# A change to a kernel

A Trainium2 kernel in Tile for eight cores. Each change is traced through the code before it is run; then its result is given, and at the end why.

## The inputs

From the reference program:

~~~python
D_MODEL = 1024
BATCH = 1
SEQ = 1024
DEPTH = 1
ATT_GROUPS = ((128, 1), (512, 4), (2048, 16))
ATT_HEADS_PER_GROUP = 4
ATT_HEADS = ATT_HEADS_PER_GROUP * len(ATT_GROUPS)
ATT_HEAD_DIM = 128
ATT_BLOCK = 128
ATT_W = ATT_HEADS * ATT_HEAD_DIM
ATT_OUT_W = ATT_HEADS_PER_GROUP * ATT_HEAD_DIM
RET_HEADS = 4
RET_QK_DIM = D_MODEL // RET_HEADS
RET_V_DIM = 2 * D_MODEL // RET_HEADS
RET_QK_W = RET_HEADS * RET_QK_DIM
RET_V_W = RET_HEADS * RET_V_DIM
RET_CHUNK = 128
D_FF = 4 * D_MODEL
IN_SPLITS = (ATT_W, ATT_W, ATT_W, RET_QK_W, RET_QK_W, RET_V_W, RET_V_W, D_MODEL, D_MODEL)
IN_W = sum(IN_SPLITS)
EPS = 1e-6
kernel_name = 'hybrid_dilated_attention_retention_block'
_drawn_inputs = setup_float32
def setup_float32(seed: int = 0) -> dict:
    key = jax.random.key(0)
    ks = jax.random.split(key, 14)
    def nrm(k, shape, scale):
        return scale * jax.random.normal(k, shape, jnp.float32)
    return {
        'x': nrm(ks[0], (BATCH, SEQ, D_MODEL), 1.0),
        'norm1_g': 1.0 + nrm(ks[1], (DEPTH, D_MODEL), 0.02),
        'w_in': nrm(ks[2], (DEPTH, D_MODEL, IN_W), D_MODEL ** -0.5),
        'q_norm_g': 1.0 + nrm(ks[3], (DEPTH, ATT_HEADS, ATT_HEAD_DIM), 0.02),
        'k_norm_g': 1.0 + nrm(ks[4], (DEPTH, ATT_HEADS, ATT_HEAD_DIM), 0.02),
        'ret_gn_g': 1.0 + nrm(ks[5], (DEPTH, RET_V_W), 0.02),
        'ret_gn_b': nrm(ks[6], (DEPTH, RET_V_W), 0.02),
        'w_proj_a': nrm(ks[7], (DEPTH, ATT_OUT_W, D_MODEL), ATT_OUT_W ** -0.5),
        'w_proj_b': nrm(ks[8], (DEPTH, RET_V_W, D_MODEL), RET_V_W ** -0.5),
        'w_out': nrm(ks[9], (DEPTH, D_MODEL, D_MODEL), D_MODEL ** -0.5),
        'norm2_g': 1.0 + nrm(ks[10], (DEPTH, D_MODEL), 0.02),
        'w_up': nrm(ks[11], (DEPTH, D_MODEL, D_FF), D_MODEL ** -0.5),
        'w_down': nrm(ks[12], (DEPTH, D_FF, D_MODEL), D_FF ** -0.5),
    }
def setup_float32(seed=0):
    import zlib
    import numpy as np
    out = dict(_drawn_inputs(seed))
    spreads = {}
    factors = {'norm1_g': 3.518,
     'q_norm_g': 8.0,
     'k_norm_g': 8.0,
     'ret_gn_g': 8.0,
     'ret_gn_b': 8.0,
     'norm2_g': 11.417}
    for name, (base, spread) in spreads.items():
        noise = np.random.default_rng([zlib.crc32(name.encode()), seed]).standard_normal(out[name].shape)
        drawn = base * np.exp(spread * noise) if base else spread * noise
        out[name] = jnp.asarray(drawn.astype(out[name].dtype))
    for name, factor in factors.items():
        out[name] = (out[name] * factor).astype(out[name].dtype)
    return out
def setup_inputs():
    return {k: jnp.asarray(v).astype(jnp.bfloat16) for k, v in setup_float32(0).items()}
~~~

## The kernel

This version passes the check below.

~~~python
import numpy as np
import ml_dtypes
import concourse.bass as bass
from concourse import mybir
BF = mybir.dt.bfloat16
F32 = mybir.dt.float32
ALU = mybir.AluOpType
ACT = mybir.ActivationFunctionType
EPS = 1e-6
P = 128
NEG = -1.0e30
MANUAL = {mybir.EngineType.PE}
LNEXP = "natural_log_exp_and_others"
GROUPS = [list(range(8))]
def input_shard_spec():
    return {"x": (None, ("core_a", "core_b", "hbm"), None)}
def _att_bias():
    i = np.arange(128)[:, None].astype(np.float64)
    j = np.arange(128)[None, :].astype(np.float64)
    out = np.zeros((4, 128, 3, 256), np.float32)
    for p in range(4):
        for g, dil in enumerate((1, 4, 16)):
            slope = 2.0 ** (-8.0 * (g * 4 + p + 1) / 12.0)
            for kb in range(2):
                d = i - j + (128 if kb == 0 else 0)
                if g < 2:
                    ok = (d >= 0) & (d <= 128)
                    b = -slope * d * dil
                else:
                    ok = (d >= 0) & (d % 4 == 0)
                    b = -slope * d * 4
                out[p, :, g, kb * 128:(kb + 1) * 128] = np.where(ok, b, NEG)
    return out.reshape(4, 128, 768)
def _ret_table():
    b = np.arange(128)[:, None].astype(np.float64)
    c = np.arange(1024)[None, :].astype(np.float64)
    out = np.zeros((4, 128, 1024), np.float64)
    for p in range(4):
        lg = np.log(1.0 - 2.0 ** (-5.0 - p))
        d = c - b
        out[p] = np.where(d >= 0, np.exp(lg * np.maximum(d, 0.0)), 0.0) / 16.0
    return out.astype(ml_dtypes.bfloat16)
def _consts():
    eye = np.eye(128, dtype=np.float32)
    E = np.zeros((128, 4, 224), np.float32)
    for r in range(4):
        for i in range(r, 128, 4):
            E[i, r, 96 + (i - r) // 4] = 1.0
    H = np.zeros((128, 516), np.float32)
    for l in range(128):
        H[l, 4 * l + 3] = 1.0
    return np.concatenate([eye, E.reshape(128, 896), H], axis=1).astype(ml_dtypes.bfloat16)
def kernel(tc, ins, outs):
    nc = tc.nc
    out = outs[0]
    x = ins["x"][0]
    w_in = ins["w_in"][0].rearrange("(k p) c -> p k c", p=P)
    wproja = ins["w_proj_a"][0].rearrange("(k p) c -> p k c", p=P)
    wprojb = ins["w_proj_b"][0].rearrange("(k p) c -> p k c", p=P)
    wout_d = ins["w_out"][0].rearrange("(k p) c -> p k c", p=P)
    wup_d = ins["w_up"][0].rearrange("(k p) c -> p k c", p=P)
    wdn_d = ins["w_down"][0].rearrange("(k p) c -> p k c", p=P)
    c_bias = nc.inline_tensor(_att_bias(), name="c_bias")
    c_ret = nc.inline_tensor(_ret_table(), name="c_ret")
    c_mat = nc.inline_tensor(_consts(), name="c_mat")
    pid = nc.partition_id()
    odd = pid % 2
    spid = nc.sync.partition_id()
    pair = nc.sync.snap(spid // 2, min_val=0, max_val=3)
    s_odd = nc.sync.snap(spid % 2, min_val=0, max_val=1)
    s_even = nc.sync.snap(1 - s_odd, min_val=0, max_val=1)
    o_pair = nc.sync.snap(pair & (s_odd * 3), min_val=0, max_val=3)
    e_pair = nc.sync.snap(pair & (s_even * 3), min_val=0, max_val=3)
    vec, act, pe, pool, sp = nc.vector, nc.scalar, nc.tensor, nc.gpsimd, nc.sync
    def bank(ps, tag, dtype=F32, name=None):
        n = 512 if dtype == F32 else 1024
        return ps.tile([P, n], dtype, tag=tag, name=name or tag)
    with tc.sbuf_pool(name="base", bufs=1, side="left") as base, \
            tc.sbuf_pool(name="wlate", bufs=1, side="left") as wl:
        ident = base.tile([P, 128], BF, name="ident")
        ones = base.tile([P, 128], BF, name="ones")
        sr = base.tile([P, 16, 512], BF, name="sr")
        send = sr[:, 0:8, :]
        recv = sr[:, 8:16, :]
        gat = sr[:].rearrange("p (r a) f -> p r (a f)", a=2)
        pre = tc.sbuf_pool(name="pre", bufs=1, side="right")
        pre_ = pre.__enter__()
        x_own = pre_.tile([P, 1024], BF, name="x_own")
        xT_own = base.tile([P, 8, 128], BF, name="xT_own")
        xg_own = base.tile([P, 8, 128], BF, name="xg_own")
        prow = base.tile([16, 128], BF, name="prow")
        pcol = base.tile([P, 16], F32, name="pcol")
        g2T = base.tile([P, 8, 128], BF, name="g2T")
        epst = base.tile([P, 1], F32, name="epst")
        sp.dma_start(out=x_own[:], in_=x)
        act.dma_start(out=ident[:], in_=c_mat[:, 0:128])
        for i, nm in enumerate(("norm1_g", "norm2_g")):
            act.dma_start(out=prow[8 * i:8 * i + 8, :], in_=ins[nm][0].rearrange("(k p) -> k p", p=P))
        vec.memset(ones[:], 1.0)
        vec.memset(epst[:], EPS)
        act.preload_act_table_set(LNEXP)
        wout = wl.tile([P, 8, 1024], BF, name="wout")
        XT = wl.tile([P, 16, 512], BF, name="XT")
        W3 = wl.tile([P, 24, 512], BF, name="W3")
        wup0 = wl.tile([P, 8, 512], BF, name="wup0")
        wup = [wup0[:], W3[:, 0:8, :], W3[:, 8:16, :], W3[:, 16:24, :], XT[:, 0:8, :], XT[:, 8:16, :]]
        xg_all = XT[:].rearrange("p (r a) b -> p r (a b)", a=2)
        xT = XT[:].rearrange("p (r a) (k t) -> p r (a k) t", a=2, k=4)
        wsl = W3[:].rearrange("p a b -> p (a b)").rearrange("p (s k c) -> p s k c", s=12, k=8)
        ret_cols = [(4608 + 128 * i, 256) for i in range(2)] + [(5632 + 128 * i, 256) for i in range(2)] \
            + [(8704 + 128 * i, 512) for i in range(4)] + [(6656 + 128 * i, 512) for i in range(4)]
        att_cols = [(1536 * (n % 2) + 512 * (n // 2), 128) for n in range(6)] + [(10752 + 128 * i, 256) for i in range(2)] \
            + [(8704 + 384, 512)] + [(3072 + 512 * g, 128) for g in range(3)]
        qrow = base.tile([6, 128], BF, name="qrow")
        def load_qk_norm():
            for m, nm in ((0, "q_norm_g"), (1, "k_norm_g")):
                sp.dma_start(out=qrow[3 * m:3 * m + 3, :],
                             in_=ins[nm][0].rearrange("(g h) d -> g h d", h=4)[:, bass.ds(pair, 1), :].rearrange("g h d -> (g h) d"))
        def load_slice(i):
            (ra, rs_), (aa, as_) = ret_cols[i], att_cols[i]
            col = (s_even * ra + e_pair * rs_ + s_odd * aa + o_pair * as_).with_bounds(max_val=12672)
            return sp.dma_start(out=wsl[:, i, :, :], in_=w_in[:, :, bass.ds(col, 128)])
        load_qk_norm()
        for i in range(2):
            load_slice(i)
        def load_up(i):
            sp.dma_start(out=wup[i], in_=wup_d[:, :, i * 512:(i + 1) * 512])
        def prefetch():
            sp.dma_start(out=wgb[:], in_=w_in[:, :, 11776:12800])
            sp.dma_start(out=wpa[:], in_=wproja)
            sp.dma_start(out=wpb[:, 0:8, :], in_=wprojb[:, 0:8, :])
            sp.dma_start(out=wpb[:, 8:16, :], in_=wprojb[:, 8:16, :])
            sp.dma_start(out=wout[:], in_=wout_d)
            load_up(0)
        def after(later, earlier):
            tc.add_manual_dep(later.ins, earlier.ins.name,
                              mybir.DependencyInfo(mybir.DependencyClass.Sync, mybir.DependencyReason.DATA), reason="queue order")
        mark = base.tile([P, 1], F32, name="mark")
        so = base.tile([P, 2], F32, name="so")
        ro = base.tile([P, 1], F32, name="ro")
        with tc.psum_pool(name="preps", bufs=1) as pps, \
                tc.manual_schedule(engines=MANUAL):
            xn_own = pre_.tile([P, 1024], BF, name="xn_own")
            tg = bank(pps, "tg", BF)
            pe.transpose(tg[:, 0:16], prow[0:16, :], ident[0:16, 0:16])
            vec.tensor_copy(out=pcol[:], in_=tg[:, 0:16])
            pool.tensor_copy(out=g2T[:], in_=pcol[:, 8:16].unsqueeze(2).to_broadcast([P, 8, 128]))
            j1 = pre_.tile([P, 512], BF, name="j1")
            j2 = pre_.tile([P, 512], BF, name="j2")
            act.activation(out=j1[:], in_=x_own[:, 0:512], func=ACT.Square, accum_out=so[:, 0:1])
            vec.tensor_tensor_reduce(out=j2[:], in0=x_own[:, 512:1024], in1=x_own[:, 512:1024], scale=1.0 / 1024, scalar=EPS,
                                     op0=ALU.mult, op1=ALU.add, accum_out=so[:, 1:2])
            act.activation(out=ro[:], in_=so[:, 0:1], func=ACT.Ln, scale=1.0 / 1024, bias=so[:, 1:2])
            act.activation(out=ro[:], in_=ro[:], func=ACT.Exp, scale=-0.5)
            tr = bank(pps, "tr", BF)
            for k in range(8):
                pe.transpose(tr[:, k * 128:(k + 1) * 128], x_own[:, k * 128:(k + 1) * 128], ident[:])
            for hk in range(2):
                vec.tensor_scalar(out=xn_own[:, 512 * hk:512 * hk + 512], in0=x_own[:, 512 * hk:512 * hk + 512],
                                  scalar1=ro[:], scalar2=None, op0=ALU.mult)
            for hk in range(2):
                tp = bank(pps, f"tp{hk}", BF)
                for k in range(4):
                    kk = 4 * hk + k
                    pe.transpose(tp[:, k * 128:(k + 1) * 128], xn_own[:, kk * 128:(kk + 1) * 128], ident[:])
                vec.tensor_tensor(out=xg_own[:, 4 * hk:4 * hk + 4, :], in0=tp[:, 0:512].rearrange("p (k t) -> p k t", k=4),
                                  in1=pcol[:, 4 * hk:4 * hk + 4].unsqueeze(2).to_broadcast([P, 4, 128]), op=ALU.mult)
            act.copy(out=xT_own[:].rearrange("p k t -> p (k t)"), in_=tr[:])
        pre.__exit__(None, None, None)
        right = tc.sbuf_pool(name="wproj", bufs=1, side="right")
        wp = right.__enter__()
        wpa = wp.tile([P, 4, 1024], BF, name="wpa")
        wpb = wp.tile([P, 16, 1024], BF, name="wpb")
        wgb = wp.tile([P, 8, 1024], BF, name="wgb")
        xg_flat = xg_own[:].rearrange("p k t -> p (k t)")
        with tc.manual_schedule(engines={mybir.EngineType.Pool}), \
                tc.collective(replica_groups=GROUPS, shared_outs=[xg_all], sems=2) as cc:
            incs = [cc.remote_dma_broadcast_einops(xg_all[:, :, 512 * i:512 * i + 512], xg_flat[:, 512 * i:512 * i + 512],
                                                   remote_sem=cc.sems[i], repeat="R p f -> S p R f") for i in range(2)]
            first = pool.memset(mark[:], 0.0)
            for i in range(2):
                cc.wait_inc(cc.sems[i], incs[i], acquire=[xg_all[:, :, 512 * i:512 * i + 512]])
        for i in range(2, 12):
            after(load_slice(i), first)
        lnexp_after, pre_silu = [], []
        def nosync(later, earlier):
            tc.add_manual_dep(later.ins, earlier.ins.name,
                              mybir.DependencyInfo(mybir.DependencyClass.NoSync, mybir.DependencyReason.DATA), reason="table order")
        def rsqrt(dst, src, bias=0.0):
            a = act.activation(out=dst, in_=src, func=ACT.Ln, bias=bias)
            e = act.activation(out=dst, in_=dst, func=ACT.Exp, scale=-0.5)
            pre_silu.append(e)
            for p_ in lnexp_after:
                nosync(a, p_)
        def drive(units, *steps):
            for u in units:
                u()
                for g in steps:
                    next(g, None)
        def drain(g):
            for _ in g:
                pass
        def first_units(units):
            for lo, hi in ((0, 4), (4, 8)):
                for pt, lhs, rhs in units:
                    for k in range(lo, hi):
                        pe.matmul(pt, lhsT=lhs(k), rhs=rhs(k), start=(k == 0), stop=(k == 7))
        def q4(ap):
            return ap.rearrange("p (c t) -> p c t", c=4)
        def gate_b(ps, tags, between=()):
            pts = []
            for hb in range(2):
                pt = bank(ps, tags[hb])
                for c in range(4):
                    for k in range(8):
                        ct = 4 * hb + c
                        pe.matmul(pt[:, c * 128:(c + 1) * 128], lhsT=wgb[:, k, ct * 128:(ct + 1) * 128], rhs=xg_own[:, k, :],
                                  start=(k == 0), stop=(k == 7))
                pts.append(pt)
                for f in between[hb:hb + 1]:
                    f()
            for hb in range(2):
                act.activation(out=sgb[:, 4 * hb:4 * hb + 4, :], in_=q4(pts[hb][:]), func=ACT.Sigmoid)
        sgb = base.tile([P, 8, 128], BF, name="sgb")
        def retention():
            with tc.sbuf_pool(name="ret", bufs=1, side="left") as ar, \
                    tc.sbuf_pool(name="rwork", bufs=2, side="left") as wk_, \
                    tc.psum_pool(name="rps", bufs=1) as ps:
                rt = ar.tile([P, 1024], BF, name="rt")
                gnG = ar.tile([P, 512], BF, name="gnG")
                gnB = ar.tile([P, 512], BF, name="gnB")
                sp.dma_start(out=rt[:], in_=c_ret[bass.ds(pair, 1), :, :].rearrange("a p c -> (a p) c"))
                sp.dma_start(out=gnG[:], in_=ins["ret_gn_g"][0:1, bass.ds(pair * 512, 512)].to_broadcast([P, 512]))
                sp.dma_start(out=gnB[:], in_=ins["ret_gn_b"][0:1, bass.ds(pair * 512, 512)].to_broadcast([P, 512]))
                prefetch()
                qT = ar.tile([P, 2, 1024], BF, name="qT")
                kT = ar.tile([P, 2, 1024], BF, name="kT")
                v = ar.tile([P, 8, 512], BF, name="v")
                sgt = ar.tile([P, 8, 512], BF, name="sgt")
                G2 = ar.tile([P, 8, 512], BF, name="G2")
                sT = [ar.tile([P, (8 - j) * 128], BF, name=f"sT{j}") for j in range(8)]
                class PS:
                    def tile(self, shape, dtype, tag=None, name=None):
                        return ps.tile(shape, dtype, tag=tag, name=name, bufs={"tp": 2, "mm": 3, "o": 3}[tag])
                psx = PS()
                sched = tc.manual_schedule(engines=MANUAL)
                sched.__enter__()
                def run_T(group, split=False):
                    units = []
                    for dst, w, d, h in group:
                        pt = bank(psx, "mm")
                        units.append((pt[:], (lambda k, w=w, d=d: wsl[:, w + d, k, :]), (lambda k, h=h: xT[:, 4 * h:4 * h + 4, k, :])))
                    if split:
                        first_units(units)
                    else:
                        for pt, lhs, rhs in units:
                            for k in range(8):
                                pe.matmul(pt, lhsT=lhs(k), rhs=rhs(k), start=(k == 0), stop=(k == 7))
                    for (pt, _, _), (dst, w, d, h) in zip(units, group):
                        if h == 0:
                            act.copy(out=dst[:, d, h * 512:(h + 1) * 512], in_=pt)
                        else:
                            vec.tensor_copy(out=dst[:, d, h * 512:(h + 1) * 512], in_=pt)
                def proj_v(t):
                    pt = bank(psx, "mm")
                    for k in range(8):
                        pe.matmul(pt[:], lhsT=xT[:, t, k, :], rhs=wsl[:, 8:12, k, :],
                                  start=(k == 0), stop=(k == 7))
                    act.copy(out=v[:, t, :], in_=pt[:])
                silus = []
                def proj_g(t):
                    pt = bank(psx, "mm")
                    n = 384 if t < 4 else 512
                    for k in range(8):
                        pe.matmul(pt[:, 0:n], lhsT=xT[:, t, k, :], rhs=wsl[:, 4:4 + n // 128, k, :],
                                  start=(k == 0), stop=(k == 7))
                    silus.append(act.activation(out=sgt[:, t, 0:n], in_=pt[:, 0:n], func=ACT.Silu))
                    pool.tensor_tensor(out=G2[:, t, 0:n], in0=sgt[:, t, 0:n], in1=gnB[:, 0:n], op=ALU.mult)
                    pool.tensor_tensor(out=sgt[:, t, 0:n], in0=sgt[:, t, 0:n], in1=gnG[:, 0:n], op=ALU.mult)
                    if n < 512:
                        pool.tensor_copy(out=G2[:, t, n:512], in_=gnB[:, n:512])
                        pool.tensor_copy(out=sgt[:, t, n:512], in_=gnG[:, n:512])
                def qk(j):
                    for h in range(j // 4, 2):
                        q0 = max(j, 4 * h) * 128
                        n = (h + 1) * 512 - q0
                        pt = bank(psx, "mm")
                        for d in range(2):
                            pe.matmul(pt[:, 0:n], lhsT=kT[:, d, j * 128:(j + 1) * 128], rhs=qT[:, d, q0:q0 + n],
                                      start=(d == 0), stop=(d == 1))
                        o = q0 - j * 128
                        vec.tensor_tensor(out=sT[j][:, o:o + n], in0=pt[:, 0:n], in1=rt[:, o:o + n], op=ALU.mult)
                def av(i):
                    o = bank(psx, "o")
                    for j in range(i + 1):
                        pe.matmul(o[:], lhsT=sT[j][:, (i - j) * 128:(i - j + 1) * 128], rhs=v[:, j, :],
                                  start=(j == 0), stop=(j == i))
                    st = wk_.tile([P, 6], F32, tag="st", name="st")
                    mv = wk_.tile([P, 2], F32, tag="mv", name="mv")
                    rs = wk_.tile([P, 1], F32, tag="rs", name="rs")
                    nm = wk_.tile([P, 1], F32, tag="nm", name="nm")
                    vec.bn_stats(out=st[:], in_=o[:])
                    vec.bn_aggr(out=mv[:], in_=st[:])
                    rsqrt(rs[:], mv[:, 1:2], epst[:])
                    vec.tensor_scalar(out=nm[:], in0=mv[:, 0:1], scalar1=rs[:], scalar2=-1.0, op0=ALU.mult, op1=ALU.mult)
                    nr = wk_.tile([P, 512], BF, tag="nr", name="nr")
                    act.activation(out=nr[:], in_=o[:], func=ACT.Identity, bias=nm[:], scale=rs[:])
                    t1 = wk_.tile([P, 512], BF, tag="t1", name="t1")
                    vec.tensor_tensor(out=t1[:], in0=nr[:], in1=sgt[:, i, :], op=ALU.mult)
                    t2 = wk_.tile([P, 512], BF, tag="t2", name="t2")
                    vec.tensor_tensor(out=t2[:], in0=t1[:], in1=G2[:, i, :], op=ALU.add)
                    def fin():
                        tp = bank(psx, "tp", BF)
                        for c in range(4):
                            pe.transpose(tp[:, c * 128:(c + 1) * 128], t2[:, c * 128:(c + 1) * 128], ident[:])
                        vec.tensor_copy(out=send[:, i, :], in_=tp[:, 0:512])
                    return fin
                def avs(chunks):
                    f = []
                    for i in chunks:
                        f.append(av(i))
                        yield
                        if len(f) > (1 if i < 5 else 2):
                            f.pop(0)()
                    for n in f[:-1]:
                        yield
                        n()
                    gate_b(psx, ("mm", "mm"), f[-1:])
                tu = [(dst, w, d, h) for dst, w in ((qT, 0), (kT, 2)) for d in range(2) for h in range(2)]
                run_T(tu[:2], split=True)
                for u in tu[2:]:
                    run_T([u])
                load_up(1)
                for t in range(8):
                    proj_g(t)
                    qk(t)
                load_up(2)
                pre = act.preload_act_table_set(LNEXP)
                for si in silus:
                    nosync(pre, si)
                lnexp_after.append(pre)
                g = avs(range(8))
                proj_v(0)
                drive([lambda t=t: proj_v(t) for t in range(1, 8)], g)
                drain(g)
                lnexp_after.clear()
                lnexp_after.clear()
                sched.__exit__(None, None, None)
        def attention():
            with tc.sbuf_pool(name="att", bufs=1, side="left") as ar, \
                    tc.sbuf_pool(name="awork", bufs=2, side="left") as wk_, \
                    tc.psum_pool(name="aps", bufs=1) as ps:
                bias = ar.tile([P, 3, 256], F32, name="bias")
                cm = ar.tile([P, 1412], BF, name="cm")
                sp.dma_start(out=cm[:], in_=c_mat[:, 128:1540])
                sp.dma_start(out=bias[:].rearrange("p g c -> p (g c)"), in_=c_bias[bass.ds(pair, 1), :, :].rearrange("a p c -> (a p) c"))
                prefetch()
                E = cm[:, 0:896].rearrange("p (r c) -> p r c", r=4)
                H = cm[:, 896:1412]
                qT = [ar.tile([P, 1024], BF, name=f"qT{g}") for g in range(3)]
                kT = [ar.tile([P, 1024], BF, name=f"kT{g}") for g in range(3)]
                va = ar.tile([P, 8, 128], BF, name="va")
                vb = ar.tile([P, 8, 256], BF, name="vb")
                xS_t = ar.tile([P, 8, 512], BF, name="xS")
                xS = [a.rearrange("p k (r l) -> p k r l", r=4) for a in (recv, xS_t[:])]
                gqk = ar.tile([P, 6], F32, name="gqk")
                class PS:
                    def tile(self, shape, dtype, tag=None, name=None):
                        return ps.tile(shape, dtype, tag=tag, name=name, bufs={"g": 3, "mm": 3, "o": 1, "den": 1}[tag])
                psx = PS()
                sched = tc.manual_schedule(engines=MANUAL)
                sched.__enter__()
                fins, tags = [], ["mm", "mm", "mm", "o", "den"] * 3
                def proj_qk(units):
                    us = []
                    for h, g, m in units:
                        pt = bank(psx, tags.pop(0))
                        us.append((pt[:], (lambda k, g=g, m=m: wsl[:, 2 * g + m, k, :]), (lambda k, h=h: xT[:, 4 * h:4 * h + 4, k, :])))
                    first_units(us)
                    for (pt, _, _), (h, g, m) in zip(us, units):
                        sq = wk_.tile([P, 512], BF, tag="sq", name="sq", bufs=3)
                        act.activation(out=sq[:], in_=pt, func=ACT.Square)
                        def fin(pt=pt, sq=sq, h=h, g=g, m=m):
                            sp_ = bank(psx, "g")
                            pe.matmul(sp_[:], lhsT=ones[:], rhs=sq[:], start=True, stop=True)
                            rr = wk_.tile([P, 512], F32, tag="f", name="rr", bufs=3)
                            act.activation(out=rr[:], in_=sp_[:], func=ACT.Ln, scale=1.0 / 128, bias=epst[:])
                            act.activation(out=rr[:], in_=rr[:], func=ACT.Exp, scale=-0.5)
                            vec.scalar_tensor_tensor(out=(qT, kT)[m][g][:, h * 512:(h + 1) * 512], in0=pt, scalar=gqk[:, 3 * m + g:3 * m + g + 1],
                                                     in1=rr[:], op0=ALU.mult, op1=ALU.mult)
                        fins.append(fin)
                    while len(fins) > 2:
                        fins.pop(0)()
                def tok_s(ap, h, r):
                    return ap[:, h * 512:(h + 1) * 512].rearrange("p (l r) -> p l r", r=4)[:, :, r]
                def proj_va(t):
                    pt = bank(psx, "mm")
                    for k in range(8):
                        pe.matmul(pt[:, 0:128], lhsT=xT[:, t, k, :], rhs=wsl[:, 9, k, :], start=(k == 0), stop=(k == 7))
                    vec.tensor_copy(out=va[:, t, :], in_=pt[:, 0:128])
                def proj_vb(t):
                    pt = bank(psx, "mm")
                    h, r = t // 4, t % 4
                    for k in range(8):
                        pe.matmul(pt[:, 0:256], lhsT=xS[h][:, k, r, :],
                                  rhs=wsl[:, 10:12, k, :], start=(k == 0), stop=(k == 7))
                    vec.tensor_copy(out=vb[:, t, :], in_=pt[:, 0:256])
                def soft(h):
                    mA = wk_.tile([P, 4], BF, tag="mA", name="mA")
                    mB = wk_.tile([P, 4], BF, tag="mB", name="mB")
                    sA, sB = [], []
                    for u in range(4):
                        c = 4 * h + u
                        nA = 128 if c == 0 else 256
                        k0 = 0 if c == 0 else (c - 1) * 128
                        pt = bank(psx, "g")
                        pe.matmul(pt[:, 0:nA], lhsT=qT[0][:, c * 128:(c + 1) * 128], rhs=kT[0][:, k0:k0 + nA], start=True, stop=True)
                        s = wk_.tile([P, 256], F32, tag=f"sA{u}", name="sA", bufs=1)
                        vec.tensor_tensor_reduce(out=s[:, 0:nA], in0=pt[:, 0:nA], in1=bias[:, 0, 256 - nA:256], scale=1.0, scalar=NEG,
                                                 op0=ALU.add, op1=ALU.max, accum_out=mA[:, u:u + 1])
                        sA.append((s, nA))
                        nB = 128 * (h + 1)
                        pt = bank(psx, "g")
                        for g in (1, 2):
                            if h == 0:
                                keys = tok_s(kT[g], 0, u)
                            else:
                                keys = kT[g][:].rearrange("p (l r) -> p l r", r=4)[:, :, u]
                            pe.matmul(pt[:, (g - 1) * nB:g * nB], lhsT=tok_s(qT[g], h, u), rhs=keys, start=True, stop=True)
                        s = wk_.tile([P, 512], F32, tag=f"sB{u}", name="sB", bufs=1)
                        vec.tensor_tensor_reduce(out=s[:, 0:2 * nB].rearrange("p (g n) -> p g n", g=2),
                                                 in0=pt[:, 0:2 * nB].rearrange("p (g n) -> p g n", g=2),
                                                 in1=bias[:, 1:3, 256 - nB:256], scale=1.0, scalar=NEG,
                                                 op0=ALU.add, op1=ALU.max, accum_out=mB[:, u:u + 1])
                        sB.append((s, nB))
                        yield
                    pm = bank(psx, "g")
                    for r in range(4):
                        for j in range(4):
                            pe.matmul(pm[:, r:r + 1], lhsT=E[:, r, 96 - 32 * j:224 - 32 * j], rhs=mA[:, j:j + 1],
                                      start=(j == 0), stop=(j == 3))
                    for j in range(4):
                        for r in range(4):
                            o = 3 - r + 128 * j
                            pe.matmul(pm[:, 4 + j:5 + j], lhsT=H[:, o:o + 128], rhs=mB[:, r:r + 1],
                                      start=(r == 0), stop=(r == 3))
                    nM = wk_.tile([P, 8], F32, tag="nM", name="nM")
                    vec.tensor_tensor(out=nM[:, 0:4], in0=pm[:, 0:4], in1=mB[:], op=ALU.max)
                    vec.tensor_tensor(out=nM[:, 4:8], in0=pm[:, 4:8], in1=mA[:], op=ALU.max)
                    nN = wk_.tile([P, 8], F32, tag="nN", name="nN")
                    vec.tensor_scalar(out=nN[:], in0=nM[:], scalar1=-1.0, scalar2=None, op0=ALU.mult)
                    yield
                    oT = bank(psx, "o")
                    dn = bank(psx, "den")
                    pts = []
                    for u in range(4):
                        s, nA = sA[u]
                        pA = wk_.tile([P, 256], BF, tag="pA", name="pA")
                        act.activation(out=pA[:, 0:nA], in_=s[:, 0:nA], func=ACT.Exp, bias=nN[:, 4 + u:5 + u])
                        s, nB = sB[u]
                        pB = wk_.tile([P, 512], BF, tag="pB", name="pB")
                        act.activation(out=pB[:, 0:2 * nB], in_=s[:, 0:2 * nB], func=ACT.Exp, bias=nN[:, u:u + 1])
                        tp = bank(psx, "g", BF)
                        n = 0
                        for b in range(nA // 128):
                            pe.transpose(tp[:, n * 128:(n + 1) * 128], pA[:, b * 128:(b + 1) * 128], ident[:])
                            n += 1
                        for b in range(2 * nB // 128):
                            pe.transpose(tp[:, n * 128:(n + 1) * 128], pB[:, b * 128:(b + 1) * 128], ident[:])
                            n += 1
                        pT = wk_.tile([P, 768], BF, tag=f"pT{u}", name="pT", bufs=1)
                        vec.tensor_copy(out=pT[:, 0:n * 128], in_=tp[:, 0:n * 128])
                        pts.append((pT, nA // 128, nB // 128))
                        yield
                    def acc(dst, lhsA, lhsB):
                        for u in range(4):
                            pT, a, _ = pts[u]
                            c = 4 * h + u
                            for b in range(a):
                                pe.matmul(dst[:, u * 128:(u + 1) * 128], lhsT=lhsA(c - (a - 1) + b), rhs=pT[:, b * 128:(b + 1) * 128],
                                          start=(u == 0 and b == 0), stop=False, skip_group_check=True)
                            if u % 2 == 1:
                                yield
                        for u in range(4):
                            pT, a, nb = pts[u]
                            for g in range(2):
                                for b in range(nb):
                                    n = a + g * nb + b
                                    pe.matmul(dst[:].rearrange("p (l r) -> p l r", r=4)[:, :, u],
                                              lhsT=lhsB(4 * b + u, g),
                                              rhs=pT[:, n * 128:(n + 1) * 128], start=False, stop=(g == 1 and b == nb - 1),
                                              skip_group_check=True)
                            if u % 2 == 1:
                                yield
                    yield from acc(dn, lambda kb: ones[:], lambda kt, g: ones[:])
                    rc = wk_.tile([P, 512], F32, tag="f", name="rc", bufs=3)
                    act.activation(out=rc[:], in_=dn[:], func=ACT.Ln)
                    act.activation(out=rc[:], in_=rc[:], func=ACT.Exp, scale=-1.0)
                    yield from acc(oT, lambda kb: va[:, kb, :], lambda kt, g: vb[:, kt, g * 128:(g + 1) * 128])
                    vec.tensor_tensor(out=send[:, 4 * h:4 * h + 4, 0:128], in0=oT[:].rearrange("p (s t) -> p s t", s=4),
                                      in1=rc[:].rearrange("p (s t) -> p s t", s=4), op=ALU.mult)
                def gate(h, j):
                    pt = bank(psx, "mm")
                    for k in range(8):
                        pe.matmul(pt[:], lhsT=wsl[:, 6 + j, k, :], rhs=xT[:, 4 * h:4 * h + 4, k, :], start=(k == 0), stop=(k == 7))
                    z = wk_.tile([P, 512], F32, tag="f", name="z", bufs=3)
                    vec.tensor_scalar(out=z[:], in0=pt[:], scalar1=-80.0, scalar2=None, op0=ALU.max)
                    act.activation(out=z[:], in_=z[:], func=ACT.Exp, scale=-1.0)
                    act.activation(out=z[:], in_=z[:], func=ACT.Ln, bias=1.0)
                    dst = send[:, 4 * h:4 * h + 4, 128 + 128 * j:256 + 128 * j]
                    sg = wk_.tile([P, 512], BF, tag="sq", name="sg", bufs=3)
                    act.activation(out=sg[:], in_=z[:], func=ACT.Exp, scale=-1.0)
                    if j < 2:
                        vec.tensor_copy(out=dst, in_=sg[:].rearrange("p (s t) -> p s t", s=4))
                    else:
                        vec.tensor_tensor(out=dst, in0=pt[:].rearrange("p (s t) -> p s t", s=4),
                                          in1=sg[:].rearrange("p (s t) -> p s t", s=4), op=ALU.mult)
                def gq_prep():
                    tp = bank(psx, "g", BF)
                    pe.transpose(tp[:, 0:6], qrow[0:6, :], ident[0:6, 0:6])
                    vec.tensor_scalar(out=gqk[:, 0:3], in0=tp[:, 0:3], scalar1=128.0 ** -0.5, scalar2=None, op0=ALU.mult)
                    vec.tensor_copy(out=gqk[:, 3:6], in_=tp[:, 3:6])
                pool.memset(send[:, 4:8, 384:512], 1.0)
                for h in range(2):
                    for k in range(8):
                        pool.tensor_copy(out=xS[h][:, k, :, :].rearrange("p r (R l) -> p R l r", R=4),
                                         in_=xT[:, 4 * h:4 * h + 4, k, :].rearrange("p R (l r) -> p R l r", r=4))
                qu = [(h, n // 2, n % 2) for n in range(6) for h in range(2)]
                proj_qk(qu[:2])
                gq_prep()
                for u in qu[2:]:
                    proj_qk([u])
                load_up(1)
                g0, g1 = soft(0), soft(1)
                fins.pop(0)()
                proj_vb(0)
                fins.pop(0)()
                proj_vb(1)
                drive([lambda t=t: proj_vb(t) for t in range(2, 4)] +
                      [lambda t=t: (proj_va(2 * t), proj_va(2 * t + 1)) for t in range(2)], g0)
                gate(0, 0)
                next(g0)
                drive([lambda h=h, j=j: gate(h, j) for h, j in ((1, 0), (0, 1), (1, 1))], g0)
                load_up(2)
                next(g0)
                for _ in range(4):
                    next(g0)
                    next(g0)
                    next(g1)
                gate(0, 2)
                drain(g0)
                next(g1)
                drive([lambda t=t: (proj_vb(t), proj_va(t)) for t in range(4, 8)], g1)
                drain(g1)
                gate_b(psx, ("g", "g"))
                sched.__exit__(None, None, None)
        ss = base.tile([P, 8], F32, name="ss")
        for role in tc.Switch(odd, 2):
            (retention, attention)[role]()
        with tc.sbuf_pool(name="post", bufs=1, side="left") as po, tc.psum_pool(name="tps", bufs=8) as tps:
            wup += [po.tile([P, 8, 512], BF, name=f"wup{i}")[:] for i in range(6, 8)]
            wd = [po.tile([P, 32, 512], BF, name="wd0")]
            with tc.manual_schedule(engines={mybir.EngineType.Pool}), \
                    tc.collective(replica_groups=GROUPS, shared_outs=[recv], sems=1) as cc:
                (rsem,) = cc.sems
                inc = cc.remote_dma_broadcast_einops(recv, send, remote_sem=rsem, rearrange="R p S f -> S p R f")
                cc.wait_inc(rsem, inc, acquire=[recv])
                late = [pool.dma_start(out=wup[i], in_=wup_d[:, :, i * 512:(i + 1) * 512]) for i in range(3, 7)]
            w7 = sp.dma_start(out=wup[7], in_=wup_d[:, :, 7 * 512:8 * 512])
            after(w7, late[0])
            for i in range(2):
                after(sp.dma_start(out=wd[0][:, 16 * i:16 * i + 16, :], in_=wdn_d[:, 16 * i:16 * i + 16, 0:512]), late[0])
            rpair = recv.rearrange("p (h o) f -> p h o f", o=2)
            gr = po.tile([P, 4, 128], BF, name="gr")
            vec.tensor_tensor(out=gr[:], in0=rpair[:, :, 0, 384:512], in1=rpair[:, :, 1, 384:512], op=ALU.mult)
            yT = po.tile([P, 8, 128], BF, name="yT")
            for hb in range(2):
                pA, pB = bank(tps, "t"), bank(tps, "t")
                for c in range(4):
                    ct = 4 * hb + c
                    for k in range(4):
                        pe.matmul(pA[:, c * 128:(c + 1) * 128], lhsT=wpa[:, k, ct * 128:(ct + 1) * 128], rhs=recv[:, 2 * k + 1, 0:128],
                                  start=(k == 0), stop=(k == 3))
                t1 = po.tile([P, 4, 128], F32, tag="y1", name="y1")
                for i in range(2):
                    vec.tensor_tensor(out=t1[:, 2 * i:2 * i + 2, :], in0=q4(pA[:])[:, 2 * i:2 * i + 2, :],
                                      in1=recv[:, 2 * (2 * hb + i) + 1, 128:384].rearrange("p (a b) -> p a b", a=2), op=ALU.mult)
                for c in range(4):
                    ct = 4 * hb + c
                    for k in range(16):
                        pe.matmul(pB[:, c * 128:(c + 1) * 128], lhsT=wpb[:, k, ct * 128:(ct + 1) * 128],
                                  rhs=recv[:, 2 * (k // 4), (k % 4) * 128:(k % 4 + 1) * 128] if k % 4 < 3 else gr[:, k // 4, :],
                                  start=(k == 0), stop=(k == 15))
                t2 = po.tile([P, 4, 128], F32, tag="y2", name="y2")
                vec.tensor_tensor(out=t2[:], in0=q4(pB[:]), in1=sgb[:, 4 * hb:4 * hb + 4, :], op=ALU.mult)
                vec.tensor_tensor(out=yT[:, 4 * hb:4 * hb + 4, :], in0=t1[:], in1=t2[:], op=ALU.add)
            right.__exit__(None, None, None)
            with tc.sbuf_pool(name="late", bufs=1, side="right") as la:
                wd.append(la.tile([P, 32, 512], BF, name="wd1"))
                for i in range(2):
                    sp.dma_start(out=wd[1][:, 16 * i:16 * i + 16, :], in_=wdn_d[:, 16 * i:16 * i + 16, 512:1024])
                hT = la.tile([P, 32, 128], BF, name="hT")
                x2T = la.tile([P, 8, 128], BF, name="x2T")
                xg2 = la.tile([P, 8, 128], BF, name="xg2")
                xps = [bank(tps, "t"), bank(tps, "t")]
                for kh in range(2):
                    for hb in range(2):
                        for c in range(4):
                            ct = 4 * hb + c
                            for k in range(4 * kh, 4 * kh + 4):
                                pe.matmul(xps[hb][:, c * 128:(c + 1) * 128], lhsT=wout[:, k, ct * 128:(ct + 1) * 128], rhs=yT[:, k, :],
                                          start=(k == 0 and c == 0), stop=(k == 7), skip_group_check=True)
                for hb in range(2):
                    s = slice(4 * hb, 4 * hb + 4)
                    vec.tensor_tensor(out=x2T[:, s, :], in0=q4(xps[hb][:]), in1=xT_own[:, s, :], op=ALU.add)
                    vec.tensor_tensor(out=xg2[:, s, :], in0=x2T[:, s, :], in1=g2T[:, s, :], op=ALU.mult)
                o_sb = la.tile([P, 1024], BF, name="o_sb")
                x2 = la.tile([P, 1024], BF, name="x2")
                sq = la.tile([P, 8, 128], BF, name="sq2")
                rr = la.tile([P, 1], F32, name="rr2")
                mm = la.tile([P, 1], F32, name="mm2")
                act.activation(out=sq[:], in_=x2T[:], func=ACT.Square)
                for ub in range(8):
                    pt = bank(tps, "t")
                    for c in range(4):
                        f = 4 * ub + c
                        for k in range(8):
                            pe.matmul(pt[:, c * 128:(c + 1) * 128], lhsT=wup[f // 4][:, k, (f % 4) * 128:(f % 4 + 1) * 128], rhs=xg2[:, k, :],
                                      start=(k == 0), stop=(k == 7))
                    rl = la.tile([P, 512], F32, tag="rl", name="rl", bufs=2)
                    act.activation(out=rl[:], in_=pt[:], func=ACT.Relu)
                    vec.tensor_tensor(out=hT[:, 4 * ub:4 * ub + 4, :], in0=q4(pt[:]), in1=q4(rl[:]), op=ALU.mult)
                    if ub == 1:
                        p2 = bank(tps, "t")
                        for k in range(8):
                            pe.matmul(p2[:, 0:1], lhsT=sq[:, k, :], rhs=ones[:, 0:1], start=(k == 0), stop=(k == 7))
                        vec.tensor_scalar(out=mm[:], in0=p2[:, 0:1], scalar1=1.0 / 1024, scalar2=EPS, op0=ALU.mult, op1=ALU.add)
                        vec.reciprocal(out=rr[:], in_=mm[:])
                        p3 = bank(tps, "t", BF)
                        for k in range(8):
                            pe.transpose(p3[:, k * 128:(k + 1) * 128], x2T[:, k, :], ident[:])
                        act.copy(out=x2[:], in_=p3[:])
                with tc.collective(replica_groups=GROUPS, shared_outs=[gat], sems=4) as cc:
                    for n, (a, b) in enumerate(((0, 256), (256, 512), (512, 768), (768, 1024))):
                        pt = bank(tps, "t")
                        w = wd[a // 512]
                        for f in range(32):
                            pe.matmul(pt[:, 0:b - a], lhsT=hT[:, f, :], rhs=w[:, f, a % 512:a % 512 + b - a], start=(f == 0), stop=(f == 31))
                        vec.scalar_tensor_tensor(out=o_sb[:, a:b], in0=pt[:, 0:b - a], scalar=rr[:], in1=x2[:, a:b], op0=ALU.mult, op1=ALU.add)
                        inc = cc.remote_dma_broadcast_einops(gat[:, :, a:b], o_sb[:, a:b], remote_sem=cc.sems[n], repeat="R p f -> S p R f")
                        cc.wait_inc(cc.sems[n], inc, acquire=[gat[:, :, a:b]])
                        sp.dma_start(out=out[0].rearrange("(r p) f -> p r f", p=P)[:, :, a:b], in_=gat[:, :, a:b])
~~~

## The check

Each version is built for the chip and then run in the instruction-level simulator with its race detector on. The run must end, and the outputs must be finite and agree with the reference within bounds. A version can fail by a data race, a semaphore race, a deadlock, NaN or inf, wrong values, a read of memory that it has not written, or a refusal by the build. The simulator fills memory that was never written with NaN and refuses most reads of bytes that still belong to an earlier tile. Tile gives a tile its slot at its first write; tiles of one tag take their slots in the order in which the code first writes them, while other ready work may be reordered; a deadlock over slots is found when the kernel is built. The race detector takes semaphore waits and drains, with what follows from them, as order. Queue order serves between TensorE's matmuls and transposes, except in the row-tile case below; on another engine it does not order a compute instruction's write after an earlier compute instruction's read, whatever the distance. It also counts as data races, when nothing orders them, two engines on one PSUM bank and 32-partition quadrant, reads included; two matmuls from different row tiles of one tiling mode into one bank and quadrant; and two Pool instructions in which different Q7 cores both read or both write the same 16 partitions, the cores being counted from each operand's start partition. A wait on an engine's compute instruction covers its earlier compute instructions. Most reads of SBUF or PSUM bytes last written under another tensor's name are refused, padding included.

## Change 1, to the kernel above

~~~diff
--- before.py
+++ after.py
@@ -120,9 +120,9 @@
             (ra, rs_), (aa, as_) = ret_cols[i], att_cols[i]
             col = (s_even * ra + e_pair * rs_ + s_odd * aa + o_pair * as_).with_bounds(max_val=12672)
             return sp.dma_start(out=wsl[:, i, :, :], in_=w_in[:, :, bass.ds(col, 128)])
-        load_qk_norm()
         for i in range(2):
             load_slice(i)
+        load_qk_norm()
         def load_up(i):
             sp.dma_start(out=wup[i], in_=wup_d[:, :, i * 512:(i + 1) * 512])
         def prefetch():
@@ -163,8 +163,14 @@
                 for k in range(4):
                     kk = 4 * hk + k
                     pe.transpose(tp[:, k * 128:(k + 1) * 128], xn_own[:, kk * 128:(kk + 1) * 128], ident[:])
-                vec.tensor_tensor(out=xg_own[:, 4 * hk:4 * hk + 4, :], in0=tp[:, 0:512].rearrange("p (k t) -> p k t", k=4),
-                                  in1=pcol[:, 4 * hk:4 * hk + 4].unsqueeze(2).to_broadcast([P, 4, 128]), op=ALU.mult)
+                kk = 4 * hk
+                vec.tensor_tensor(out=xg_own[:, kk:kk + 2, :], in0=tp[:, 0:256].rearrange("p (k t) -> p k t", k=2),
+                                  in1=pcol[:, kk:kk + 2].unsqueeze(2).to_broadcast([P, 2, 128]), op=ALU.mult)
+                for k in (2, 3):
+                    act.activation(out=xg_own[:, kk + k, :], in_=tp[:, k * 128:(k + 1) * 128], func=ACT.Copy, scale=pcol[:, kk + k:kk + k + 1])
+            wm = bank(pps, "tw")
+            for k in range(9):
+                pe.matmul(wm[:], lhsT=xg_own[:, 0, :], rhs=xg_own[:, 0:4, :], start=True, stop=True)
             act.copy(out=xT_own[:].rearrange("p k t -> p (k t)"), in_=tr[:])
         pre.__exit__(None, None, None)
         right = tc.sbuf_pool(name="wproj", bufs=1, side="right")
@@ -270,16 +276,15 @@
                 silus = []
                 def proj_g(t):
                     pt = bank(psx, "mm")
-                    n = 384 if t < 4 else 512
+                    n = 384
                     for k in range(8):
                         pe.matmul(pt[:, 0:n], lhsT=xT[:, t, k, :], rhs=wsl[:, 4:4 + n // 128, k, :],
                                   start=(k == 0), stop=(k == 7))
                     silus.append(act.activation(out=sgt[:, t, 0:n], in_=pt[:, 0:n], func=ACT.Silu))
                     pool.tensor_tensor(out=G2[:, t, 0:n], in0=sgt[:, t, 0:n], in1=gnB[:, 0:n], op=ALU.mult)
                     pool.tensor_tensor(out=sgt[:, t, 0:n], in0=sgt[:, t, 0:n], in1=gnG[:, 0:n], op=ALU.mult)
-                    if n < 512:
-                        pool.tensor_copy(out=G2[:, t, n:512], in_=gnB[:, n:512])
-                        pool.tensor_copy(out=sgt[:, t, n:512], in_=gnG[:, n:512])
+                    pool.tensor_copy(out=G2[:, t, n:512], in_=gnB[:, n:512])
+                    pool.tensor_copy(out=sgt[:, t, n:512], in_=gnG[:, n:512])
                 def qk(j):
                     for h in range(j // 4, 2):
                         q0 = max(j, 4 * h) * 128
@@ -327,8 +332,8 @@
                         n()
                     gate_b(psx, ("mm", "mm"), f[-1:])
                 tu = [(dst, w, d, h) for dst, w in ((qT, 0), (kT, 2)) for d in range(2) for h in range(2)]
-                run_T(tu[:2], split=True)
-                for u in tu[2:]:
+                run_T(tu[:3], split=True)
+                for u in tu[3:]:
                     run_T([u])
                 load_up(1)
                 for t in range(8):
@@ -341,7 +346,9 @@
                 lnexp_after.append(pre)
                 g = avs(range(8))
                 proj_v(0)
-                drive([lambda t=t: proj_v(t) for t in range(1, 8)], g)
+                drive([lambda t=t: proj_v(t) for t in range(1, 4)], g)
+                load_up(4)
+                drive([lambda t=t: proj_v(t) for t in range(4, 8)], g)
                 drain(g)
                 lnexp_after.clear()
                 lnexp_after.clear()
@@ -398,8 +405,8 @@
                     for k in range(8):
                         pe.matmul(pt[:, 0:128], lhsT=xT[:, t, k, :], rhs=wsl[:, 9, k, :], start=(k == 0), stop=(k == 7))
                     vec.tensor_copy(out=va[:, t, :], in_=pt[:, 0:128])
-                def proj_vb(t):
-                    pt = bank(psx, "mm")
+                def proj_vb(t, tag="mm"):
+                    pt = bank(psx, tag)
                     h, r = t // 4, t % 4
                     for k in range(8):
                         pe.matmul(pt[:, 0:256], lhsT=xS[h][:, k, r, :],
@@ -520,37 +527,62 @@
                     pe.transpose(tp[:, 0:6], qrow[0:6, :], ident[0:6, 0:6])
                     vec.tensor_scalar(out=gqk[:, 0:3], in0=tp[:, 0:3], scalar1=128.0 ** -0.5, scalar2=None, op0=ALU.mult)
                     vec.tensor_copy(out=gqk[:, 3:6], in_=tp[:, 3:6])
-                pool.memset(send[:, 4:8, 384:512], 1.0)
                 for h in range(2):
                     for k in range(8):
                         pool.tensor_copy(out=xS[h][:, k, :, :].rearrange("p r (R l) -> p R l r", R=4),
                                          in_=xT[:, 4 * h:4 * h + 4, k, :].rearrange("p R (l r) -> p R l r", r=4))
                 qu = [(h, n // 2, n % 2) for n in range(6) for h in range(2)]
-                proj_qk(qu[:2])
                 gq_prep()
-                for u in qu[2:]:
+                proj_qk(qu[:3])
+                for u in qu[3:]:
                     proj_qk([u])
                 load_up(1)
                 g0, g1 = soft(0), soft(1)
                 fins.pop(0)()
                 proj_vb(0)
                 fins.pop(0)()
-                proj_vb(1)
-                drive([lambda t=t: proj_vb(t) for t in range(2, 4)] +
-                      [lambda t=t: (proj_va(2 * t), proj_va(2 * t + 1)) for t in range(2)], g0)
+                proj_vb(1, "o")
+                proj_vb(2, "g")
+                next(g0)
                 gate(0, 0)
                 next(g0)
-                drive([lambda h=h, j=j: gate(h, j) for h, j in ((1, 0), (0, 1), (1, 1))], g0)
+                gate(1, 0)
+                next(g0)
+                proj_vb(3)
+                next(g0)
+                gate(0, 1)
+                next(g0)
+                proj_va(0)
+                proj_va(1)
+                next(g0)
+                gate(1, 1)
                 load_up(2)
                 next(g0)
-                for _ in range(4):
+                proj_va(2)
+                proj_va(3)
+                next(g0)
+                gate(0, 2)
+                load_up(4)
+                next(g0)
+                proj_vb(4)
+                for t in range(4):
                     next(g0)
                     next(g0)
+                    if t == 1:
+                        proj_vb(5)
                     next(g1)
-                gate(0, 2)
                 drain(g0)
+                gate(1, 2)
                 next(g1)
-                drive([lambda t=t: (proj_vb(t), proj_va(t)) for t in range(4, 8)], g1)
+                proj_vb(6)
+                next(g1)
+                proj_vb(7)
+                next(g1)
+                proj_va(4)
+                proj_va(5)
+                next(g1)
+                proj_va(6)
+                proj_va(7)
                 drain(g1)
                 gate_b(psx, ("g", "g"))
                 sched.__exit__(None, None, None)
@@ -565,7 +597,7 @@
                 (rsem,) = cc.sems
                 inc = cc.remote_dma_broadcast_einops(recv, send, remote_sem=rsem, rearrange="R p S f -> S p R f")
                 cc.wait_inc(rsem, inc, acquire=[recv])
-                late = [pool.dma_start(out=wup[i], in_=wup_d[:, :, i * 512:(i + 1) * 512]) for i in range(3, 7)]
+                late = [pool.dma_start(out=wup[i], in_=wup_d[:, :, i * 512:(i + 1) * 512]) for i in (3, 5, 6)]
             w7 = sp.dma_start(out=wup[7], in_=wup_d[:, :, 7 * 512:8 * 512])
             after(w7, late[0])
             for i in range(2):
@@ -620,9 +652,16 @@
                 rr = la.tile([P, 1], F32, name="rr2")
                 mm = la.tile([P, 1], F32, name="mm2")
                 act.activation(out=sq[:], in_=x2T[:], func=ACT.Square)
+                ups = [bank(tps, "t"), bank(tps, "t")]
+                for kh in range(2):
+                    for ub in range(2):
+                        for c in range(4):
+                            for k in range(4 * kh, 4 * kh + 4):
+                                pe.matmul(ups[ub][:, c * 128:(c + 1) * 128], lhsT=wup[ub][:, k, c * 128:(c + 1) * 128], rhs=xg2[:, k, :],
+                                          start=(k == 0 and c == 0), stop=(k == 7), skip_group_check=True)
                 for ub in range(8):
-                    pt = bank(tps, "t")
-                    for c in range(4):
+                    pt = ups[ub] if ub < 2 else bank(tps, "t")
+                    for c in range(4 if ub >= 2 else 0):
                         f = 4 * ub + c
                         for k in range(8):
                             pe.matmul(pt[:, c * 128:(c + 1) * 128], lhsT=wup[f // 4][:, k, (f % 4) * 128:(f % 4 + 1) * 128], rhs=xg2[:, k, :],
~~~

### Trace

1. The hunks, in order.
 - `load_qk_norm()` moves behind `load_slice(0)` and `load_slice(1)`; it writes `qrow`.
 - Each `xg_own` half is split: `vec` writes two k-tiles, and ScalarE writes two with `func=ACT.Copy, scale=pcol[...]`. Nine matmuls write a new bank `tw`, which nothing reads.
 - `proj_g` uses n=384 for all eight t.
 - `run_T(tu[:3], split=True)`: three `mm` banks at once.
 - Retention gains `load_up(4)` into `XT[:, 0:8, :]`.
 - `proj_vb` takes a tag.
 - Attention: the memset of `send[:, 4:8, 384:512]` goes, `gq_prep` moves earlier, three units start together, the `soft` steps are reordered, and `load_up(4)` and `gate(1, 2)` are added.
 - `late` becomes (3, 5, 6).
 - The first two up blocks go into `ups`, split by k halves.

2. `qrow` is read only by `gq_prep`'s transpose. Its DMA is traced well before that, and nothing in slices 0 and 1 depends on it. The move only delays it.

3. Prologue: do the two readers of `tp{hk}` collide? VectorE reads columns 0:256, ScalarE 256:512, the same bank and all quadrants. The Trainium skill's PSUM page counts even two reads as a collision. Both go through one tile `tp`, and Tile serializes two engines on one bank of a tensor, so a semaphore separates them. Outputs are disjoint: for hk=1, `xg_own[:, 4:6]` and k-tiles 6, 7. `scale` is a [P,1] fp32 SBUF column; the skill's ScalarE page allows a per-partition pointer scale, and Copy sits in every table set. `pcol` is written before, from `tg`. The collective's source `xg_flat` covers both writers, so its DMA waits for both.

4. `wm`: lhsT [128,128], rhs [128,4,128], that is 512 fp32 columns, one bank. Banks in `pps`: tg, tr, tp0, tp1, tw, five of 8. Each of the nine has `start=True`, so nothing stale is added, and writes on TensorE land in issue order. No reader exists, so it cannot affect a value.

5. `proj_g`: where is the gate for tokens 512 to 1023, columns 384:512, now? For t=0, 4 and 7 alike, `sgt[:, t, 384:512]=gnG` and `G2[:, t, 384:512]=gnB`, so `t2` carries the ungated norm there. On the odd core, `gate(1, 2)` uses `wsl[:, 8]`, column 8704+384+512*pair, and writes pt*sigmoid to `send[:, 4:8, 384:512]`, exactly the bytes the memset used to fill. `gr` multiplies the two cores' columns 384:512. The product is the gated value; the memset of ones would have been the missing factor, and its removal matches. Each of those send bytes has a writer.

6. Even-core slice 7 is now loaded and never read, and `load_up(2)` overwrites it (W3 rows 8:16 are slices 4..7). Both are writes to `W3`, so Tile orders the second DMA after the first's completion semaphore.

7. Retention's `run_T(tu[:3])`: `mm` has bufs 3 and each unit owns one bank; the copies release them, and the fourth unit waits for the first copy. That copy needs only PE work already issued. No cycle.

8. `load_up(4)`: is any token tile 0..3 read later? `xT[:, r]` is XT rows 2r and 2r+1, so wup[4] is ranks 0..3. Retention: `run_T` and `proj_g` are done, proj_v(0) precedes, and the first `drive` covers t=1,2,3; afterwards only t=4..7 follow. Attention: before the call come all `proj_qk`, the Pool copies into `xS`, gate(0,0), (0,1), (0,2), and proj_va(0..3). After it: proj_vb reads `xS`, gate(1,2) reads ranks 4:8, proj_va(4..7) likewise. Tile puts waits on PE and Pool before the DMA. Remote writes into XT ended at both `wait_inc` calls of the first collective. Both branches load wup[4], so dropping 4 from `late` leaves no gap; `late[0]` is still i=3.

9. `load_up(2)` in attention destroys slices 4..7: q/k of group 2 and gates j=0,1. gate(0,0), (1,0), (0,1), (1,1) are all traced before it. gate(·,2) uses slice 8, in wup[3], loaded after the second collective.

10. Attention start: `proj_qk(qu[:3])` takes mm, mm, mm and three `sq` slots (bufs 3), then pops one fin, which reads `gqk`; `gq_prep` is already traced. Units 3 and 4 take o, den; unit 5 takes mm and needs fin 0, popped already. Twelve of fifteen tags are used, leaving fins 10 and 11. proj_vb(0) takes the mm of unit 7, freed. proj_vb(1,"o") follows unit 8's fin. proj_vb(2,"g") is released by a VectorE copy. No wait points forward in the PE order.

11. Generators: does a bare `next` raise StopIteration? `soft` yields 4+1+4+4+4=17 times. g0 gets nine, then eight in the loop: 17, then drain. g1 gets four, then four, then drain.

12. Are `va` and `vb` written before `oT`? g0's oT starts at its 14th next, reading va 0..3 and vb 0..3; proj_vb(0..3) and proj_va(0..3) all precede its ninth. g1's oT lies in `drain(g1)`, after vb 4..7 and va 4..7.

13. Slots with bufs 1: g1's sA0 and sB0 are written at the loop's first trip, after g0's Exp read of them (6th next). pT0 of g1 comes after `drain(g0)`. `f` (bufs 3): gate(1,1), gate(0,2), rc, gate(1,2); the last needs gate(1,1)'s slot, which is long finished. o and den of g1 first write after g0's are released.

14. `ups`: per bank only c=0,k=0 starts. By the skill's PSUM page that clears the bits of the whole bank; c=1..3 at k=0 then find clear bits and overwrite, k=1..3 add, and kh=1 adds k=4..7. Could PE reorder the starter behind c=1, since PE is not manual here? All sixteen kh=0 matmuls of a bank write one bank of one tile, and Tile keeps two TensorE instructions there in queue order as traced, so the starter stays first. Columns c*128 equal f%4 for ub=0,1. The loop skips its matmuls for ub<2, and `wup[0]`, `wup[1]` are loaded. Tag `t` has 8 slots with at most a few live.

15. Forecast: every followed suspicion closes. The riskiest new access is `load_up(4)` over live `xT` tiles 0..3; it closes because `proj_va(2)`, `proj_va(3)` and `gate(0, 2)` precede it in attention, and proj_v(3) precedes it in retention. Some residue remains in builder rules for ScalarE Copy with a pointer scale. A pass is expected.

Verdict before the run: it passes the check (chance of passing: 85 in 100).

### Result

The version passed the check.

## Why change 1 passed

A near version read memory that it had not written, or went out of bounds:

~~~text
concourse.bass_interp.WorkerFailure: Worker process crashed during simulation: 2 (exit code 1), 4 (exit code 1), 8 (exit code 1)
Worker 2 raised RuntimeError: Attempt to read data for sbuf tensor gqk_900 (id: 114) accessed memory that's uninitialized
(The other workers' errors are in this exception's `raised`, and on stderr.)
~~~

From that version to this one:

~~~diff
--- before.py
+++ after.py
@@ -533,6 +533,6 @@
                                          in_=xT[:, 4 * h:4 * h + 4, k, :].rearrange("p R (l r) -> p R l r", r=4))
                 qu = [(h, n // 2, n % 2) for n in range(6) for h in range(2)]
+                gq_prep()
                 proj_qk(qu[:3])
-                gq_prep()
                 for u in qu[3:]:
                     proj_qk([u])
~~~

In the attention arm the easiest place to break is the first use of `gqk`. Each `fin` reads it as the per-partition scalar, `scalar=gqk[:, 3 * m + g:3 * m + g + 1]`, and `gq_prep` is its only writer.

`proj_qk` ends with `while len(fins) > 2: fins.pop(0)()`. With `proj_qk(qu[:2])` the list held two entries and nothing was popped, so the unchanged kernel could call `gq_prep()` afterwards. `proj_qk(qu[:3])` appends three and therefore runs one `fin` inside that first call. The change puts `gq_prep()` ahead of it, so both writes of `gqk` are traced first and the `scalar_tensor_tensor` depends on them.

The near version differs only in that order. Its message names `gqk_900` as read while uninitialized, which fits that first popped `fin`. The message names the tensor, not the instruction, but the `scalar_tensor_tensor` in `fin` is the only reader of `gqk` in the code, and the first popped `fin` is the only one traced before `gq_prep()` there. The failing workers 2, 4 and 8 are likely cores of the attention arm.

The rule here is that Tile makes a read depend on a write only if the code has already traced that write; the order comes from the code, the refusal of unwritten memory from the check and the message.

`load_up(4)` holds as well: `proj_va(2)`, `proj_va(3)` and `gate(0, 2)`, the last readers of token tiles 0 to 3 in the attention arm, are traced before it, as `proj_v(3)` is in retention.

The trace in hindsight. The forecast was right. Step 10 decided it: the three-unit start "pops one fin, which reads `gqk`; `gq_prep` is already traced". The near version's message confirms that dependence.

One statement is false. Step 8 says "Remote writes into XT ended at both `wait_inc` calls". Here each of the two `cc.wait_inc` calls only declares a coming count and holds no engine; later reads and writes of the acquired `xg_all` views wait for it. The conclusion about `load_up(4)` stands, since together the two acquired halves cover all of `XT`.

The counts recompute: 17 yields in `soft`, nine bare `next(g0)` plus eight in the loop, `oT` starting at the 14th, fins 10 and 11 left over.

The pass settles, for the simulator, the doubt left in step 15 about builder rules. The chip is not run.

To carry over. When a first batch grows in a loop that finishes deferred work above a depth limit, check whether the first deferred closure now runs inside that call, and that every tile it reads has already been written in program order.
